# A change to a kernel

A Trainium2 kernel in Tile. Each change is traced through the code before it is run; then its result is given, and at the end why.

## The inputs

From the reference program:

~~~python
D_MODEL = 1024
BATCH = 1
SEQ = 256
DEPTH = 2
DEC_BATCH = 1
DEC_SEQ = 1024
PAST_LEN = 256
GRID_W = 64
N_EVEN = (DEPTH + 1) // 2
N_ODD = DEPTH // 2
EPS = 1e-6
ROPE_BASE = 10000.0
NEG_INF = -1e30
Q_BLOCK = 128
A_HEADS = 16
A_KV_HEADS = 4
A_HEAD_DIM = 64
A_WIDTH = A_HEADS * A_HEAD_DIM
A_KV_WIDTH = A_KV_HEADS * A_HEAD_DIM
WINDOW = 128
BLOCK = 128
B_HEADS = 4
B_HEAD_DIM = 256
B_WIDTH = B_HEADS * B_HEAD_DIM
B_CHUNK = 64
B_CONV = 3
C_HEADS = 16
C_NOPE = 64
C_ROPE = 32
C_VDIM = 64
C_Q_RANK = 384
C_KV_RANK = 256
C_WIDTH = C_HEADS * C_VDIM
AB_SIZES = [A_WIDTH, A_KV_WIDTH, A_KV_WIDTH, A_WIDTH, B_WIDTH, B_WIDTH, B_WIDTH, B_WIDTH, B_WIDTH, 4 * B_HEADS]
AB_IN = sum(AB_SIZES)
AB_SPLITS = [sum(AB_SIZES[:i + 1]) for i in range(len(AB_SIZES) - 1)]
C_SIZES = [C_Q_RANK, C_KV_RANK, C_ROPE, C_WIDTH]
C_IN = sum(C_SIZES)
C_SPLITS = [sum(C_SIZES[:i + 1]) for i in range(len(C_SIZES) - 1)]
kernel_name = "hybrid_dit_swa_mlstm_mla_step"
F32 = jnp.float32
~~~

The reference program's inputs, by name, type and shape:

~~~text
x_prompt: float32 [1, 256, 1024]
x_sample: float32 [1, 1024, 1024]
cache_a_k: float32 [1, 1, 256, 4, 64]
cache_a_v: float32 [1, 1, 256, 4, 64]
state_b_mem: float32 [1, 1, 2, 4, 256, 256]
state_b_norm: float32 [1, 1, 2, 4, 256]
state_b_max: float32 [1, 1, 2, 4]
cache_c_kv: float32 [1, 1, 256, 256]
cache_c_krope: float32 [1, 1, 256, 32]
c: float32 [1, 1024]
c_ctx: float32 [1024]
norm_g: float32 [2, 1024]
w_mod: float32 [2, 1024, 3072]
b_mod: float32 [2, 3072]
w_in_ab: float32 [1, 1024, 7696]
sink_a: float32 [1, 16]
conv_b: float32 [1, 3, 2048]
gate_bias_b: float32 [1, 16]
norm_b: float32 [1, 1024]
w_out_ab: float32 [1, 2048, 1024]
w_in_c: float32 [1, 1024, 1696]
q_norm_c: float32 [1, 384]
w_qb_c: float32 [1, 384, 1536]
kv_norm_c: float32 [1, 256]
w_kvb_c: float32 [1, 256, 2048]
w_out_c: float32 [1, 1024, 1024]
final_norm: float32 [1024]
~~~

## The kernel

This version passes the check below. Parts that the changes do not touch are left out, as marked.

~~~python
import itertools
from contextlib import ExitStack
from functools import partial
import numpy as np
import concourse.bass as bass
import concourse.tile as tile
from concourse import mybir
F32 = mybir.dt.float32
F32R = mybir.dt.float32r
BF16 = mybir.dt.bfloat16
AF = mybir.ActivationFunctionType
ALU = mybir.AluOpType
# ... lines 13 to 15 left out
D = 1024
TS = 1024
TP = 256
T = TS + TP
PAST = 256
NT = T // 128
KD = D // 128
# ... lines 23 to 28 left out
def _rope_tables(n_tok, width, grid_w=64, base=10000.0):
    half = width // 4
    f32 = np.float32
    freqs = np.power(f32(base), -(np.arange(half, dtype=f32) / f32(half))).astype(f32)
# ... lines 33 to 36 left out
    for ax in range(2):
        ang = (pos[ax][None, :] * freqs[:, None]).astype(f32)
        c, s = np.cos(ang), np.sin(ang)
        r = ax * 2 * half
        cos[r:r + half] = c
        cos[r + half:r + 2 * half] = c
        sin[r:r + half] = -s
        sin[r + half:r + 2 * half] = s
    reps = 128 // width
    return np.tile(cos, (reps, 1)), np.tile(sin, (reps, 1))
def _constants():
# ... lines 48 to 57 left out
    rst = np.ones((128, T), f32)
# ... lines 59 to 66 left out
class Kern:
# ... lines 68 to 74 left out
    def later(self, f, n=1):
        if self.flow:
            self.flow.later(f, n)
        else:
            f()
# ... lines 80 to 89 left out
    def t(self, pool, shape, dt, tag, bufs=None):
        return pool.tile(shape, dt, tag=tag, name=self.nm(tag), **({"bufs": bufs} if bufs else {}))
    def set_psum(self, **banks):
        for p in getattr(self, "psum", {}).values():
            p.release()
# ... lines 95 to 104 left out
    def psT(self):
        return self.bank("T")
# ... lines 107 to 113 left out
def body(tc, I, O, dbg=None, stop_at=None):
    K = Kern(tc, I, O, dbg)
    with ExitStack() as ctx:
        K.const = ctx.enter_context(tc.tile_pool(name="const", bufs=1))
        K.dram = ctx.enter_context(tc.tile_pool(name="dram", bufs=1, space=DRAM))
        K.left = lambda n: tc.alloc_tile_pool(name=n, bufs=1, side="left", reuse_waits="tile")
        K.right = lambda n: tc.alloc_tile_pool(name=n, bufs=1, side="right", reuse_waits="tile")
        K.set_psum(S=6, T=2)
# ... lines 122 to 125 left out
def pipelined(gens, ahead):
    waiting = []
    for g in gens:
        for use in g:
            waiting.append(use)
            if len(waiting) > ahead:
                waiting.pop(0)()
            yield
    for use in waiting:
        use()
class Flow:
    def __init__(self):
        self.now, self.due = 0, {}
    def later(self, f, n):
        self.due.setdefault(self.now + n, []).append(f)
# ... lines 141 to 143 left out
    def drain(self):
        while self.due:
# ... lines 146 to 151 left out
    K.small = small
    K.ident = small[:, 0, :]
    K.mbf = c.tile([128, 3, 128], BF16, tag="mbf", name="mbf")
# ... lines 155 to 159 left out
    K.vpad = unit[:, 1:5].rearrange("p (a e) -> p a e", a=2)
    K.sel = [unit[:, 1:3], unit[:, 0:2]]
    K.mhalf = c.tile([128, 1], F32, tag="mhalf", name="mhalf")
    nc.vector.memset(K.mhalf, -0.5)
def setup_cond(K, sp):
    nc, c = K.nc, K.const
    K.condT = c.tile([128, 16], F32, tag="condT", name="condT")
# ... lines 167 to 177 left out
    K.gcol = c.tile([128, 16], F32, tag="gcol", name="gcol")
# ... lines 179 to 182 left out
    K.dma(brow, K.I["b_mod"][0, 0:2 * D].rearrange("(k p) -> k p", p=128))
    K.bcol = sp.tile([128, 16], F32, tag="bcol", name="bcol")
# ... lines 185 to 188 left out
    K.modd = [K.t(K.dram, [2, 3 * D], F32, f"modd{l}") for l in range(2)]
    K.A = [None, None]
    K.Bm = [None, None]
def mod_load(K, pool, k):
    ws = []
    for i in range(2):
        w = K.t(pool, [128, KD, 128], F32, "wm", 4)
        f = slice(i * D + k * 128, i * D + (k + 1) * 128)
        K.dma(w, K.I["w_mod"][0, :, f].rearrange("(k p) f -> p k f", p=128))
        ws.append(w)
    return ws
def mod_start(K, pool, k, ws):
    nc, l, c = K.nc, 0, K.const
    if k == 0:
        K.A[l], K.Bm[l] = [c.tile([128, 2, 8], F32, tag=f"{n}{l}", name=f"{n}{l}") for n in "AB"]
# ... lines 204 to 207 left out
    rows = K.t(pool, [2, 256], F32, "mrow", 3)
    nc.scalar.mul(rows, ps[0:2, 0:256], 0.5)
    def columns():
        pc = K.ps()
        for i in range(2):
            K.tr(pc[:, 2 * i:2 * i + 2], rows[:, i * 128:(i + 1) * 128])
        nc.vector.tensor_scalar(K.Bm[l][:, :, k], pc[:, 0:2], K.bcol[:, k:k + 1], None, ALU.add)
        nc.vector.tensor_scalar(K.A[l][:, :, k], pc[:, 2:4], K.bcol[:, 8 + k:9 + k], K.gcol[:, k:k + 1],
                                ALU.add, ALU.mult)
    return columns
def mod_ab(K, l, mv):
    nc, c = K.nc, K.const
    A = c.tile([128, 2, 8], F32, tag=f"A{l}", name=f"A{l}")
    B = c.tile([128, 2, 8], F32, tag=f"B{l}", name=f"B{l}")
    for cd in range(2):
        nc.vector.tensor_copy(B[:, cd, :], mv[:, cd, 0, :])
        nc.vector.scalar_tensor_tensor(A[:, cd, :], mv[:, cd, 1, :], 1.0, K.gcol[:, l * 8:(l + 1) * 8],
                                       ALU.add, ALU.mult)
    K.A[l], K.Bm[l] = A, B
def mod_steps(K, p, blocks, ahead, width=512):
# ... lines 228 to 230 left out
    def ask():
        if parts:
# ... lines 233 to 235 left out
            asked.append(w)
# ... lines 237 to 246 left out
    late = None
    for l, f in blocks:
        acc = K.t(p, [128, 2, width], F32, "macc", 2)
        for k in range(KD):
# ... lines 251 to 258 left out
            if late and k == 5:
                late()
                late = None
            yield
        late = partial(total, l, f, acc)
    if late:
        late()
class DenseBlock:
    def __init__(self, K, wp, cols, fn, bufs, width, src="w_in_ab"):
        self.K, self.wp, self.cols, self.fn, self.bufs, self.width = K, wp, cols, fn, bufs, width
        self.src, self.w, self.wf, self.when, self.asked = K.I[src][0], [], [], [], 0
        self.parts = 2
    def ask(self):
        K, F, a = self.K, sum(n for _, n in self.cols), 2 * self.asked
        wf = K.t(self.wp, [128, 2, self.width], F32, "wf", 2)[:, :, 0:F]
        o = 0
        for c0, n in self.cols:
            K.dma(wf[:, :, o:o + n], self.src[a * 128:(a + 2) * 128, c0:c0 + n].rearrange("(k p) f -> p k f", p=128))
            o += n
        self.asked += 1
        self.wf.append(wf)
    def split(self):
        K, F, wf = self.K, sum(n for _, n in self.cols), self.wf.pop(0)
        for k in range(2):
            wh, wl = [K.t(self.wp, [128, self.width], F32R, n, int(2 * self.bufs))[:, 0:F] for n in ("wh", "wl")]
            K.nc.scalar.copy(wh, wf[:, k])
            K.nc.gpsimd.tensor_sub(wl, wf[:, k], wh.bitcast(F32))
            self.w.append((wh, wl))
    def load(self):
        while len(self.w) < KD:
            if self.asked < KD // 2 and len(self.wf) < 2:
                self.ask()
            else:
                self.split()
    def run(self):
        units = self.fn(self.w)
        if self.K.pairs:
            for half in range(2):
                for u in units[0:2]:
                    u.products(half, 2)
                    yield u.cost / 2
            units = units[2:]
        for u in units:
            n = u.cost * (1 if self.K.pairs else self.parts)
            for i in range(n):
                u.products(i, n)
                yield u.cost / n
class Unit:
    def __init__(self, K, w, fs, F, h, l, done, across):
        self.K, self.w, self.fs, self.F, self.h, self.l, self.done, self.across = K, w, fs, F, h, l, done, across
        self.n = F if across else h.shape[2]
        self.cost = 2 if self.n == 512 else 1
    def products(self, part, n):
        K = self.K
        if not part:
            self.ps = K.ps()
        for k in range(part * KD // n, (part + 1) * KD // n):
# ... lines 316 to 319 left out
        if part == n - 1:
# ... lines 321 to 328 left out
def weave(main, n, side, total, lag=0):
    spent = 0
    for i in range(n):
        next(main, None)
        while spent * n < (i + 1 - lag) * total:
            spent += next(side, total)
    for _ in side:
        pass
class Dense:
# ... lines 338 to 342 left out
    def stream(self, n, step=0):
        for _ in range(n):
            b = self.blocks.pop(0)
            b.load()
            if self.blocks:
                self.blocks[0].load()
            for cost in b.run():
                self.t += cost if step else 0
                while step and self.t >= step:
                    next(self.mods, None)
                    self.t -= step
                yield cost
    def units(self, n):
        for _ in range(n):
            b = self.blocks.pop(0)
            b.load()
            yield from b.run()
    def pump(self, now):
# ... lines 361 to 363 left out
        if b.asked < KD // 2 and len(b.wf) < 2:
            b.ask()
            b.when.append(now + 3)
        if b.wf and len(b.w) < 2 * b.bufs - KD and now >= b.when[0]:
            b.when.pop(0)
            b.split()
def mod_cols(K, l, sp):
    nc = K.nc
    rows = K.t(sp, [32, 128], F32, "modrow", 1)
    for a in range(2):
        K.dma(rows[a * 16:(a + 1) * 16, :], K.modd[l][a, 0:2 * D].rearrange("(k p) -> k p", p=128))
    ps = K.psT()
    K.tr(ps[:, 0:32], rows)
# ... lines 377 to 379 left out
def gate_rows(K, p, l):
    return [gate_row(K, p, l, cd, f"gate{cd}") for cd in range(2)]
def gate_row(K, p, l, cd, tag="gate"):
    t = K.t(p, [128, D], F32, tag, 1)
    K.dma(t, K.modd[l][cd:cd + 1, 2 * D:3 * D].to_broadcast([128, D]))
# ... lines 385 to 392 left out
def hT_chunk(K, l, ci, xs_tiles, tmp_pool):
# ... lines 394 to 396 left out
    A, B = K.A[l], K.Bm[l]
    for k in range(KD):
# ... lines 399 to 402 left out
        nc.vector.tensor_scalar(t[:, 0:N], ps[:, 0:N], A[:, cd, k:k + 1], B[:, cd, k:k + 1], ALU.mult, ALU.add)
# ... lines 404 to 407 left out
def xT_tile(K, x, xT):
    for a in range(0, KD, 4):
# ... lines 410 to 412 left out
        dst, src = xT[:, a:a + 4, :], ps.rearrange("p (k t) -> p k t", k=4)
        if a:
            K.nc.vector.tensor_copy(dst, src)
        else:
            K.nc.scalar.copy(dst, src)
def xT_mod(K, l, ci, k, t):
# ... lines 419 to 421 left out
    nc.vector.tensor_scalar(t, t, K.A[l][:, cd, k:k + 1], K.Bm[l][:, cd, k:k + 1], ALU.mult, ALU.add)
    nc.scalar.copy(hh, t)
    (nc.gpsimd if (k + ci) % 2 else nc.vector).tensor_sub(hl, t, hh.bitcast(F32))
def norm_x(K, pool, x, bufs=5):
    nc = K.nc
    xs = K.t(pool, [128, D], F32, "xs", bufs)
    ss = K.t(pool, [128, 1], F32, "xss", 4)
    nc.scalar.activation(xs, x, AF.Square, accum_out=ss)
    r = rstd_of(K, pool, ss, D, EPS, "xr")
    nc.vector.tensor_scalar(xs, x, r[:, 0:1], None, ALU.mult)
    return xs
def x_src(K, tt):
    if tt < 8:
        return K.I["x_sample"][0, tt * 128:(tt + 1) * 128, :]
    return K.I["x_prompt"][0, (tt - 8) * 128:(tt - 7) * 128, :]
# ... lines 437 to 440 left out
def rope(K, pool, ps, P, tok0, N, tab, rot, eng=None):
# ... lines 442 to 449 left out
def split_out(K, pool, src, P, N, scale, dh, dl, eng=None):
# ... lines 451 to 462 left out
def rope_split(K, pool, ps, t0, N, scale, dh, dl):
# ... lines 464 to 471 left out
    def add():
        nc.vector.tensor_add(t, t, s)
        split = partial(split_to, K, pool, t, 128, N, scale, dh, dl)
        K.later(split) if K.spread else split()
    K.later(first) if K.spread else first()
def split_to(K, pool, src, P, N, scale, dh, dl, l=None):
# ... lines 478 to 491 left out
def vsplit_out(K, pool, src, ng, dst):
# ... lines 493 to 497 left out
    K.dma(dst, t)
def silu2_out(K, pool, ps, N, dst, tag="sz_th"):
# ... lines 500 to 502 left out
    def gate():
        nc.vector.scalar_tensor_tensor(th, th, 1.0, ps[:, 0:N], ALU.add, ALU.mult)
        K.later(lambda: K.dma(dst, th if len(dst.shape) == 2 else th.rearrange("p (c t) -> p c t", t=128)))
    K.later(gate) if K.spread else gate()
def layer_ab(K):
    nc, I = K.nc, K.I
    left, right = K.left, K.right
# ... lines 510 to 513 left out
    d["qh"], d["ql"] = [[dram([256, T], F32R, f"q{s}{g}") for g in range(4)] for s in "hl"]
    d["sza"] = [dram([256, T], F32, f"sza{g}") for g in range(4)]
    d["aT"] = [dram([KD, 128, 128], F32, f"aT{t}") for t in range(NT)]
    d["bT"] = [dram([KD, 128, 128], F32, f"bT{t}") for t in range(NT)]
# ... lines 518 to 521 left out
    hp = right("hT0")
    K.hTh, K.hTl = [], []
    for ci, (t0, N) in enumerate(CHUNKS):
        K.hTh.append(hp.tile([128, KD, N], F32R, tag=f"hh{ci}", name=f"hTh{ci}"))
        K.hTl.append(hp.tile([128, KD, N], F32R, tag=f"hl{ci}", name=f"hTl{ci}"))
    wp = K.wp = right("w0")
    sp = left("start")
    setup_cond(K, sp)
    def load_x(tt):
        x = K.t(sp, [128, D], F32, "xin", 6)
        K.dma(x, x_src(K, tt))
        ss = K.t(sp, [128, 1], F32, "xss", 4)
        jk = K.t(sp, [128, D], BF16, "xjk", 1)
        nc.scalar.activation(jk, x, AF.Square, accum_out=ss)
        r = rstd_of(K, sp, ss, D, EPS, "xr")
# ... lines 537 to 539 left out
    mods = [(0, 2 * D + f) for f in range(0, D, 512)] + [(1, f) for f in range(0, 2 * D, 512)]
    blocks = [DenseBlock(K, wp, [(O_VA, 256), (O_G, 16)], partial(a_values, K, gt), 6, 272)]
    dense = Dense(blocks)
    xT = [sp.tile([128, KD, N], F32, tag=f"xT{ci}", name=f"xT{ci}") for ci, (_, N) in enumerate(CHUNKS)]
    done, ready, late = [], [], []
    def start_x(tt):
        x = load_x(tt)
        ci, i = chunk_of(tt)
        def rest():
            xT_tile(K, x, xT[ci][:, :, i * 128:(i + 1) * 128])
            if i == CHUNKS[ci][1] // 128 - 1:
                ready.append(ci)
# ... lines 552 to 554 left out
    def start_mod(k):
        ws = mod_load(K, sp, k)
        fin = mod_start(K, sp, k, ws)
        def rest():
            fin()
            done.append(k)
            for ci in ready:
# ... lines 562 to 564 left out
    for n, a in enumerate("mxmxmxmxmxmxmxmxxx"):
        late.append(start_x(next(xs)) if a == "x" else start_mod(next(ks)))
        if n == 12:
            blocks[0].load()
        if len(late) > 2:
            late.pop(0)()
    for f in late:
        f()
    sp.release()
    gp = left("gates")
    tp = right("scr")
    K.ring = tp
    K.cvp = right("conv")
    for h in range(4):
        blocks += b_proj(K, wp, tp, h)
    blocks.append(DenseBlock(K, wp, [(O_KA, 256)], partial(a_keys, K), 6, 272))
    qs, zs = zip(*[a_proj(K, wp, g) for g in range(4)])
    blocks += [qs[0], zs[0], qs[1], zs[1], qs[2], qs[3], zs[2], zs[3]]
    zs[3].parts = 4
    mp = left("mod")
    dense.mods = mod_steps(K, mp, mods[0:2], 4)
    K.tp = gtp = left("gtmp")
    dense.run(1, 1)
    weave(gates(K, gp, gtp, gt), 5, dense.stream(1, 1), 10)
    for _ in dense.mods:
        pass
    gtp.release()
    mp.release()
    mp = left("mod1")
    dense.mods = mod_steps(K, mp, mods[2:], 4)
    dense.run(3, 0.9)
    for _ in dense.mods:
        pass
    mod_cols(K, 1, mp)
    mp.release()
    K.tp = tp
    K.y1 = [K.t(K.dram, [128, D], F32, f"y1_{t}") for t in range(NT)]
    K.y2 = [K.t(K.dram, [128, D], F32, f"y2_{t}") for t in range(NT)]
# ... lines 603 to 622 stand in the diff
    with K.tc.manual_schedule():
        K.pairs = True
        beside_memory(K, bp, dense, 23, 230)
        K.pairs, K.spread = False, True
# ... lines 627 to 638 stand in the diff
    p = left("wo2")
    wt = load_wout(K, p, w, range(2, 8))
    for _ in steps:
        pass
    while opened:
        opened.pop().release()
    hp = K.hp1 = right("hT1")
    K.hTh, K.hTl = [], []
    for ci, (t0, N) in enumerate(CHUNKS):
        K.hTh.append(hp.tile([128, KD, N], F32R, tag=f"hh{ci}", name=f"h1Th{ci}"))
        K.hTl.append(hp.tile([128, KD, N], F32R, tag=f"hl{ci}", name=f"h1Tl{ci}"))
    wp = K.w1 = right("w1")
    sp = right("cst")
    K.cblocks = c_blocks(K)
    K.cblocks[0].load()
    xst = []
    for tt in range(NT):
        if tt in (0, 8):
            gate = gate_row(K, p, 0, tt // 8)
        y = out_tile(K, p, [(d["aT"][tt], 2, 5), (d["aT"][tt], 5, 8)], wt, gate, K.y1[tt], 3)
        K.dma(K.y2[tt], y)
        xst.append(norm_x(K, sp, y, 4))
        ci, i = chunk_of(tt)
        if i == CHUNKS[ci][1] // 128 - 1:
            hT_chunk(K, 1, ci, xst, sp)
            xst = []
    sp.release()
    p.release()
def place_wout(K, p, src, wt, stage, halves, lag):
    def split(w, wf):
        wh, wl = w
        K.nc.scalar.copy(wh, wf)
        K.nc.gpsimd.tensor_sub(wl, wf, wh.bitcast(F32))
    for i, row, half in halves:
        if i == len(wt):
            ci, j = divmod(i, 4)
            if not j:
# ... lines 676 to 682 stand in the diff
def load_wout(K, p, src, ks, given=()):
    nc = K.nc
    K.wbufs = 2 * (len(ks) - len(given)) + (1 if len(ks) == 6 else 2)
    out = []
    def split(i, wf, half=None):
        wh, wl, wf = [t if half is None else t[:, half * 512:half * 512 + 512] for t in (*out[i], wf)]
        nc.scalar.copy(wh, wf)
        (nc.gpsimd if K.flow or i % 3 else nc.vector).tensor_sub(wl, wf, wh.bitcast(F32))
    def begin(i, wf):
        out.append(given[i] if i < len(given) else [K.t(p, [128, D], F32R, "w", K.wbufs) for _ in range(2)])
        if K.flow:
            split(i, wf, 0)
            K.later(partial(split, i, wf, 1))
        else:
            split(i, wf)
    for i, k in enumerate(ks):
        wf = K.t(p, [128, D], F32, "w", K.wbufs)
        def ask(i=i, k=k, wf=wf):
            K.dma(wf, src[k * 128:(k + 1) * 128, :])
            K.later(partial(begin, i, wf), 4)
        K.later(ask, 1 + 3 * i)
    return out
def out_tile(K, p, srcs, wt, gate, res, nk, each=None, xb=1, fast=False):
    nc = K.nc
    x = K.t(p, [128, D], F32, "o_x", xb)
    K.dma(x, res)
    y = K.t(p, [128, D], F32, "w", K.wbufs)
    parts = []
    for src in srcs:
        n = sum(src[i + 2] - src[i + 1] for i in range(0, len(src), 3))
        a = K.t(p, [128, nk, 128], F32, "o_a", 2)[:, 0:n, :]
# ... lines 714 to 718 left out
        ah = K.t(p, [128, nk, 128], F32R, "o_ah", 2)[:, 0:n, :]
        al = K.t(p, [128, nk, 128], F32R, "o_al", 2)[:, 0:n, :]
# ... lines 721 to 724 left out
    for n in range(2):
        sl = slice(n * 512, (n + 1) * 512)
        ps = K.ps()
        for i, ((ah, al), (wh, wl)) in enumerate(zip(parts, wt)):
# ... lines 729 to 731 left out
        nc.vector.tensor_mul(y[:, sl], ps, gate[:, sl])
# ... lines 733 to 736 left out
def a_values(K, gt, wt):
# ... lines 738 to 750 left out
    return [unit_N(K, wt, 272, tt, partial(done, tt)) for tt in range(NT)]
def a_keys(K, wt):
# ... lines 753 to 787 left out
    return [unit_T(K, wt, j * 128, ci, partial(done, j, ci)) for j in range(2) for ci in range(3)]
def a_sinks(K, ap):
    nc = K.nc
    K.sink = ap.tile([128, 16], F32, tag="sink", name="sink")
    K.dma(K.sink, K.I["sink_a"].to_broadcast([128, 16]))
def a_proj(K, wp, g):
    d = K.d
    def plain(ps, N, dh, dl):
        split_to(K, K.tp, ps, 128, N, None, dh, dl, l=K.sc(K.tp, [128, 512], F32R, "so_l"))
    def q_done(ci, j, ps):
        t0, N = CHUNKS[ci]
        dst = [d[s][g][j * 128:(j + 1) * 128, t0:t0 + N] for s in ("qh", "ql")]
        K.later(partial(rope_split, K, K.tp, ps, t0, N, None, *dst) if ci < 2 else partial(plain, ps, N, *dst))
# ... lines 801 to 803 left out
    def units(done):
        return lambda wt: [unit_T(K, wt, j * 128, ci, partial(done, ci, j)) for ci in range(3) for j in range(2)]
    q, z = units(q_done), units(z_done)
    return [DenseBlock(K, wp, [(o + g * 256, 256)], f, 6, 272) for o, f in ((O_QA, q), (O_ZA, z))]
class Attention:
    ORDER = (0, 1, 2, 8, 3, 4, 5, 9, 6, 7)
    LEAD = 12
    def __init__(self, K, ap):
        self.K, self.ap = K, ap
        self.kk = [ap.tile([128, 1792], F32R, tag=f"att_k{s}", name=f"att_k{s}") for s in "hl"]
        self.V = ap.tile([128, 14, 128], F32R, tag="att_v", name="att_v")
        self.G = [Group(self, g, b) for g in range(4) for b in self.ORDER]
# ... lines 816 to 822 left out
        self.end = t
# ... lines 824 to 829 left out
        at = lambda tick, f: self.ask.setdefault(tick, []).append(f)
        for n, G in enumerate(self.G):
            at(self.G[n - 1].s0 if n else 0, G.load)
            at(G.t1 - 3, G.load_gate)
        last = lambda g, bs, f: max([f(G) + 1 for G in self.G if G.g == g and G.b in bs], default=0)
        for g in range(4):
            for n, (part, bs, gone) in enumerate((("a", range(5), 1), ("c", range(8), 2), ("b", range(3, 8), 1),
                                                  ("p", (8, 9), 1))):
                at(last(g - gone, bs, lambda G: G.s0 + 3) or 3 * n // 2, partial(self.load_k, g, part))
                at(last(g - gone, bs, lambda G: G.t1 + 2) or 3 + 3 * n // 2, partial(self.load_v, g, part))
    def span(self, g, part):
        return {"a": (0, 0, 4), "b": (4, 4, 4), "c": (8, 8 + 2 * (g % 2), 2), "p": (10, 12, 2)}[part]
    def load_k(self, g, part):
        src, dst, n = [128 * x for x in self.span(g, part)]
        r = (g % 2) * 64
        for t, nm in zip(self.kk, ("kh", "kl")):
            for half in range(2):
                self.K.dma(t[half * 64:half * 64 + 64, dst:dst + n], self.K.d[nm][g // 2][r:r + 64, src:src + n])
    def load_v(self, g, part):
        src, dst, n = self.span(g, part)
        self.K.dma(self.V[:, dst:dst + n, :], self.K.d["vhl"][src:src + n, :, g, :].rearrange("i p d -> p i d"))
    def run(self, pump, extra):
        K, flow = self.K, self.K.flow
        for i in range(self.end + 5):
# ... lines 854 to 864 left out
            if i in self.use:
                G, k = self.use[i]
                G.turn(k)
                G.split(k)
# ... lines 869 to 886 left out
class Group:
    def __init__(self, A, g, b):
        self.A, self.g, self.b = A, g, b
# ... lines 890 to 899 left out
        self.P, self.D = {}, {}
    def load(self):
        K, d, g, b = self.A.K, self.A.K.d, self.g, self.b
        self.q = K.t(self.A.ap, [128, 4, 128], F32R, "att_q", 2)
        for half, nm in enumerate(("qh", "ql")):
            K.dma(self.q[half * 64:half * 64 + 64], d[nm][g][:, b * 128:(b + 1) * 128].rearrange("(h d) t -> d h t", d=64))
    def load_gate(self):
        K, d, g, b = self.A.K, self.A.K.d, self.g, self.b
        self.sz = K.t(self.A.ap, [128, 2, 128], F32, "att_z", 2)
        K.dma(self.sz, d["sza"][g][:, b * 128:(b + 1) * 128].rearrange("(j p) t -> p j t", p=128))
    def scores(self, h):
        K, (kh, kl), b, off, c0 = self.A.K, self.A.kk, self.b, self.off, self.c0
        S = self.D[h] = K.t(K.psum["D"], [128, 1024], F32, "D")
# ... lines 913 to 922 left out
    def peak(self, h):
        K, ap, S = self.A.K, self.A.ap, self.D[h]
# ... lines 925 to 931 left out
    def exp(self, h):
        P, nm, den = self.P[h // 2]
        i = slice(h % 2, h % 2 + 1)
        self.A.K.nc.scalar.activation(P[:, h % 2, 0:self.w + 1], self.D[h][:, self.off:769], AF.Exp,
                                      bias=nm[:, i], accum_out=den[:, i])
    def normal(self, pr):
        P, _, den = self.P[pr]
        nc = self.A.K.nc
        nc.vector.reciprocal(den, den)
        for i in range(2):
            pv = P[:, i, 0:self.w]
            nc.gpsimd.tensor_scalar(pv, pv, den[:, i:i + 1], 1.0, ALU.mult, ALU.mult)
    def turn(self, k):
        K, o = self.A.K, k * 128
        self.T = K.bank("mm")
        for h in range(4):
            K.tr(self.T[:, h * 128:(h + 1) * 128], self.P[h // 2][0][:, h % 2, o:o + 128])
    def split(self, k):
        K, ap = self.A.K, self.A.ap
        ph, pl = [K.t(ap, [128, 512], F32R, n, 2) for n in ("att_ph", "att_pl")]
        K.nc.scalar.copy(ph, self.T)
        K.nc.vector.tensor_sub(pl, self.T, ph.bitcast(F32))
        self.D[k, "p"] = ph, pl
    def weighted(self, k):
        K, kb = self.A.K, self.kbs[k]
        if k == 0:
            self.av = K.psV()
        ph, pl = self.D[k, "p"]
        K.mm(self.av, self.A.V[:, kb, :], ph, k == 0, False)
        K.mm(self.av, self.A.V[:, kb, :], pl, False, k == len(self.kbs) - 1)
    def out(self):
        K, nc, sz = self.A.K, self.A.K.nc, self.sz
        v = self.av.rearrange("p (j r t) -> p j r t", j=2, r=2)
        o = K.t(self.A.ap, [128, 2, 128], F32, "att_o", 2)
        nc.scalar.mul(o[0:64], v[64:128, :, 0, :], 0.5)
        nc.scalar.mul(o[64:128], v[0:64, :, 1, :], 0.5)
        nc.vector.scalar_tensor_tensor(o[0:64], v[0:64, :, 0, :], 0.5, o[0:64], ALU.mult, ALU.add)
        nc.vector.scalar_tensor_tensor(o[64:128], v[64:128, :, 1, :], 0.5, o[64:128], ALU.mult, ALU.add)
        def gated():
# ... lines 971 to 1002 stand in the diff
                m = src[x + 2] - src[x + 1]
                K.dma(a[:, o:o + m, :], src[x][src[x + 1]:src[x + 2]].rearrange("k p t -> p k t"))
# ... lines 1005 to 1035 stand in the diff
        for n, k in [(n, k) for n in range(2) for k in range(2 * nk)]:
            if not k:
                ps[n] = K.ps()
            sl = slice(n * 512, (n + 1) * 512)
            (ah, al), (wh, wl) = T[i]["s"][k // nk], wt[k]
            h, l = ah[:, k % nk, :], al[:, k % nk, :]
            K.mm(ps[n], h, wh[:, sl], k == 0, False)
            K.mm(ps[n], h, wl[:, sl], False, False)
            K.mm(ps[n], l, wh[:, sl], False, k == 2 * nk - 1)
            if n and k % nk == nk - 1:
                K.later(partial(split, i + 1, k // nk))
            if k == 2 * nk - 1:
                K.later(partial(taken, i, n, ps[n]))
            yield
def gates(K, pp, gp, gt):
    nc, I = K.nc, K.I
    cw = gp.tile([48, 128], F32, tag="cwr", name="cwr")
    K.dma(cw, I["conv_b"][0].rearrange("j (k p) -> (j k) p", p=128))
    K.cw = pp.tile([128, 3, 16], F32, tag="cw", name="cw")
    ps = K.psT()
    K.tr(ps[:, 0:48], cw)
    pv = ps[:, 0:48].rearrange("p (j k) -> p j k", j=3)
    nc.vector.tensor_scalar(K.cw[:, :, 0:8], pv[:, :, 0:8], 0.5, None, ALU.mult)
    nc.vector.tensor_scalar(K.cw[:, :, 8:16], pv[:, :, 8:16], 1.0 / 32, None, ALU.mult)
    nb = gp.tile([8, 128], F32, tag="nbr", name="nbr")
    K.dma(nb, I["norm_b"].rearrange("a (k p) -> (a k) p", p=128))
    K.nb = pp.tile([128, 8], F32, tag="nb", name="nb")
    ps = K.psT()
    K.tr(ps[:, 0:8], nb)
    nc.vector.tensor_scalar(K.nb, ps[:, 0:8], 0.5, None, ALU.mult)
    n0 = gp.tile([16, 128], F32, tag="n0r", name="n0r")
    K.dma(n0, I["state_b_norm"][0, 0].rearrange("d h (j p) -> (d h j) p", p=128))
    K.n0 = pp.tile([128, 2, 4, 2, 2], F32, tag="n0", name="n0")
    K.n1 = pp.tile([128, 2, 4, 2], F32, tag="n1", name="n1")
# ... lines 1070 to 1106 left out
    LI = gp.tile([36, T], F32, tag="LI", name="LI")
    LF = gp.tile([36, T], F32, tag="LF", name="LF")
    for src, dst in ((GI, LI), (GF, LF)):
        yield
        for c0, n in ((0, 4), (4, 4), (8, 2)):
# ... lines 1112 to 1114 left out
            nc.scalar.copy(dst[:, c0 * 128:(c0 + n) * 128], ps[0:36, 0:n * 128])
    rst = gp.tile([36, T], F32, tag="rst", name="rst")
# ... lines 1117 to 1121 left out
    B = gp.tile([36, T], F32, tag="gB", name="gB")
    M = gp.tile([36, T], F32, tag="gM", name="gM")
# ... lines 1124 to 1128 left out
    for lo, hi, ini in ((0, TS, True), (TS, T, False)):
        for rows, rev in ((f, False), (b, True)):
            v = [X[rows, lo:hi] for X in (M, LF, LI)]
            if rev:
                v = [X[:, ::-1] for X in v]
            nc.vector.tensor_tensor_scan(v[0], v[1], v[2], m0[rows, :] if ini else 0.0, ALU.add, ALU.max)
    O = K.O["new_state_b_max"]
    K.dma(O[0, 0, 0:1, :].rearrange("a h -> h a"), M[f, T - 1:T])
# ... lines 1137 to 1177 left out
    K.w0 = pp.tile([128, 2, 4, NT], F32, tag="w0b", name="w0b")
# ... lines 1179 to 1181 left out
    yield
    K.cols = []
    for nm, src in (("cv", v), ("cws", ws), ("cem", M)):
# ... lines 1185 to 1189 left out
        K.cols.append(col)
def b_proj(K, wp, tp, h):
    nc, d = K.nc, K.d
    def qk_block(qk, wt):
        pre = [[], []]
        return [unit_T(K, wt, j * 128, ci, lambda ps, ci=ci, j=j: K.later(partial(taken, pre[j], ps, ci, qk, j)))
                for j in range(2) for ci in range(3)]
    def taken(pre, ps, ci, qk, j):
        N = CHUNKS[ci][1]
        p = K.sc(tp, [128, 516], F32, "cpre")
        pre.append(p)
# ... lines 1201 to 1227 left out
    def by_token(f):
        return lambda wt: [unit_N(K, wt, 256, tt, lambda ps, tt=tt: K.later(partial(f, ps, tt))) for tt in range(NT)]
# ... lines 1230 to 1239 left out
    def z_block(wt):
        if h == 3:
            K.cvp.release()
# ... lines 1243 to 1250 left out
        return [unit_T(K, wt, j * 128, ci, partial(done, ci, j)) for ci in range(3) for j in range(2)]
    return [DenseBlock(K, wp, [(o + h * 256, 256)], f, 6, 272) for o, f in
            ((O_QB, partial(qk_block, 0)), (O_KB, partial(qk_block, 1)), (O_VB, by_token(v_split)), (O_OB, by_token(o_tanh)), (O_ZB, z_block))]
class Visit:
    STEPS = ((-7, "load"), (-6, "load_keys"), (-5, "load_scores"), (-5, "load_state"), (-4, "load_other"),
# ... lines 1256 to 1258 left out
             (1, "update"), (6, "gated"), (-3, "decay"), (-2, "decay_split"), (-2, "state_split"), (-1, "split"),
             (1, "normal"), (2, "mixed"), (3, "rms"), (4, "scaled"))
    def __init__(self, K, bp, h, st, kept, c, dr, sample, first, last, other, turn=False):
        self.K, self.bp, self.h, self.st, self.kept = K, bp, h, st, kept
# ... lines 1263 to 1268 left out
    def load(self):
        K, d, h, c, dr = self.K, self.K.d, self.h, self.c, self.dr
        bc = lambda x, n: x.unsqueeze(0).to_broadcast([128, n, 128])
        if self.other or not self.turn:
            self.X = K.t(self.bp, [128, 1028], F32R, "in", 4)
            a = 0 if self.other else 256
            K.dma(self.X[:, a:], d["in"][h][c][:, a:])
            if self.turn:
                self.kept[c] = self
        if self.other:
            self.um = K.t(self.bp, [128, 2, 128], F32, "um", 3)
            K.dma(self.um, bc(d["g"][h, c, dr, 0:2], 2))
        if not self.zero:
            self.wi = K.t(self.bp, [128, 1, 128], F32, "wi", 3)
            K.dma(self.wi, bc(d["g"][h, c, dr, 2:3], 1))
    def part(self, o):
        return self.K.d["st"][self.h][self.c][:, o:o + 256]
    def load_keys(self):
        if not self.other and not self.turn and self.renew:
            self.km = self.K.t(self.bp, [128, 256], F32, "km", 3)
            self.K.dma(self.km, self.part(0))
# ... lines 1290 to 1294 left out
        K, I, h, dr = self.K, self.K.I, self.h, self.dr
# ... lines 1296 to 1299 left out
    def load_other(self):
        if not self.other and not self.turn:
            self.ho = self.K.t(self.bp, [128, 256], F32, "ho", 3)
            self.K.dma(self.ho, self.part(256))
    def load_gate(self):
        if not self.other:
            self.tho = self.K.t(self.bp, [128, 256], F32, "tho", 3)
            self.K.dma(self.tho, self.part(512))
    def load_silu(self):
        if not self.other:
            self.sz = self.K.t(self.bp, [128, 256], F32, "sz", 3)
            self.K.dma(self.sz, self.part(768))
    def masked(self):
        K, nc = self.K, self.K.nc
# ... lines 1314 to 1318 left out
        K, nc = self.K, self.K.nc
# ... lines 1320 to 1335 left out
        K, nc, c, um = self.K, self.K.nc, self.c, self.um
# ... lines 1337 to 1355 left out
    def split(self):
        K, nc = self.K, self.K.nc
# ... lines 1358 to 1370 left out
        K = self.K
# ... lines 1372 to 1391 left out
        K, nc, c = self.K, self.K.nc, self.c
# ... lines 1393 to 1403 left out
        K, nc, out = self.K, self.K.nc, self.H
# ... lines 1405 to 1440 left out
    def keep_keys(self):
        if self.other and not self.turn and self.keyed:
            self.K.dma(self.part(0), self.km)
# ... lines 1444 to 1446 left out
    def keep_out(self):
        if self.other and not self.turn:
            self.K.dma(self.part(256), self.ho)
# ... lines 1450 to 1454 left out
    def store(self):
        if not self.other:
            self.K.dma(self.K.d["bT"][self.c][2 * self.h:2 * self.h + 2].rearrange("j p t -> p j t"),
# ... lines 1458 to 1471 left out
def beside_memory(K, bp, dense, n, total):
    vs = [v for h in range(4) for v in visits(K, bp, h)]
    flow = K.flow
    units, spent = dense.units(n), 0
    lead = -min(o for o, _ in Visit.STEPS)
    slots = lead + 2 * len(vs) + max(o for o, _ in Visit.STEPS)
    for s in range(slots):
        flow.now = s
        for o, name in Visit.STEPS:
            i, odd = divmod(s - lead - o, 2)
# ... lines 1482 to 1484 left out
        while spent * slots < (s + 1) * total:
            spent += next(units, total)
        dense.pump(s)
# ... lines 1488 to 1494 left out
def c_blocks(K):
    d = K.dc = {}
    dram = lambda shape, dt, n: K.t(K.dram, shape, dt, n)
    d["qr"] = [[dram([128, T], F32R, f"cqr{s}{j}") for j in range(4)] for s in range(2)]
    d["kr"] = [dram([32, 1536], F32R, f"ckr{s}") for s in range(2)]
    d["sz"] = [dram([128, T], F32, f"csz{j}") for j in range(8)]
    d["aT"] = [dram([KD, 128, 256], F32, f"caT{c}") for c in range(5)]
    def z_block(z, wt):
# ... lines 1503 to 1505 left out
        return [unit_T(K, wt, j * 128, ci, partial(done, ci, j)) for ci in range(3) for j in range(2)]
    def u_block(b, wt):
        return [unit_N(K, wt, (384, 288)[b], tt, partial(latent, K, b, tt)) for tt in range(NT)]
# ... lines 1509 to 1511 left out
def latent(K, b, tt, ps):
# ... lines 1513 to 1522 left out
    if b and tt >= 8:
        rows = slice((tt - 8) * 128, (tt - 7) * 128)
        K.dma(K.O["new_cache_c_krope"][0, 0, rows, :], u[:, 256:288])
        cko = K.t(p, [128, 256], F32, "cko", 1)
        nc.vector.tensor_mul(cko, u[:, 0:256], K.kvb)
        K.dma(K.O["new_cache_c_kv"][0, 0, rows, :], cko)
# ... lines 1529 to 1537 left out
def kv_latent(K, ci, dst):
    t0, N = CHUNKS[ci] if ci < 3 else (0, 256)
    c, o = ((0, 0), (1, 0), (2, 256), (2, 0))[ci]
    for k in range(2):
# ... lines 1542 to 1545 left out
        split_sb(K, pt[:, 0:N], *[t[c][:, k, o:o + N] for t in dst], scale=None if ci == 3 else K.ncol[:, 3 + k:4 + k])
# ... lines 1547 to 1555 left out
        split_to(K, K.cu2, ps, P, N, None, dh, dl, l=K.t(K.cu2, [128, 512], F32, "rp_t", 2))
# ... lines 1557 to 1567 left out
def split_sb(K, src, h, l, scale=None):
# ... lines 1569 to 1575 left out
def layer_c(K):
    nc, I, d = K.nc, K.I, K.dc
    left, right = K.left, K.right
    lq = left("latq")
    whole = [K.t(lq, [128, 3, T], F32R, "cq", 2) for _ in range(2)]
    cq = K.cq = [[t[:, :, o:o + n] for o, n in CHUNKS] for t in whole]
    cu = left("cu")
    K.szp = right("szp")
# ... lines 1584 to 1587 left out
    K.kvb = cu.tile([128, 256], F32, tag="kvb", name="kvb")
    K.dma(K.kvb, I["kv_norm_c"].to_broadcast([128, 256]))
    K.rtab = cu.tile([128, 2, TS], F32, tag="rtabc", name="rtabc")
    K.cc = cu.tile([128, 2, 288], F32, tag="cc", name="cc")
    dense = Dense(K.cblocks)
# ... lines 1593 to 1595 left out
    dense.run(1)
# ... lines 1597 to 1601 left out
    dense.mods = mod_steps(K, cm, [(1, 2 * D + f) for f in range(0, D, 256)], 4, 256)
    dense.run(3, 0.8)
    for _ in dense.mods:
        pass
    cm.release()
    K.szp.release()
    p = K.cu2 = left("cu2")
# ... lines 1609 to 1616 left out
    K.u = {}
    K.behind = {(0, 5): [partial(q_latent, K, 0)], (0, 9): [partial(q_latent, K, 1)], (1, 1): [partial(q_latent, K, 2)]}
    for n in range(8):
        K.behind[1, n + 2] = [partial(q_rope, K, wr, n % 4, n // 4)]
    K.behind[1, 5].append(partial(k_rope, K, 0))
    K.behind[1, 9].append(partial(k_rope, K, 1))
    dense.run(2)
    K.w1.release()
    K.hp1.release()
# ... lines 1626 to 1637 left out
    p.release()
    cu.release()
    ap = C.ap = left("catt")
# ... lines 1641 to 1649 left out
    K.set_psum(S=3, T=3, V=1, mm=1)
# ... lines 1651 to 1653 left out
    def start_fin():
        for pool in (sets[1], sets[0], wp, lp):
            pool.release()
        p = fin["p"] = right("fin")
        more = [K.t(lq, [128, 3, D], F32R, "cq", 2) for _ in range(2)]
        fin["w"] = load_wout(K, p, I["w_out_c"][0], range(KD), [[t[:, k, :] for t in more] for k in range(3)])
        fin["fn"] = p.tile([128, D], F32, tag="fn", name="fn")
        K.dma(fin["fn"], I["final_norm"].unsqueeze(0).to_broadcast([128, D]))
    def out(tt):
        p = fin["p"]
        if tt in (0, 8):
            fin["gate"] = gate_row(K, p, 1, tt // 8)
        src = d["aT"][tt // 2][:, :, (tt % 2) * 128:(tt % 2) * 128 + 128]
        dst = K.O["y_sample"][0, tt * 128:(tt + 1) * 128] if tt < 8 else K.O["y_prompt"][0, (tt - 8) * 128:(tt - 7) * 128]
# ... lines 1668 to 1670 left out
        y = out_tile(K, p, [(src, 0, 4), (src, 4, 8)], fin["w"], fin["gate"], K.y2[tt], 4, square, fast=tt == NT - 1)
        nc.vector.tensor_add(ss[:, 2:3], ss[:, 0:1], ss[:, 1:2])
        r = rstd_of(K, p, ss[:, 2:3], D, EPS, "fr")
        for n in range(0, D, 512):
            sl = slice(n, n + 512)
            nc.vector.scalar_tensor_tensor(y[:, sl], y[:, sl], r[:, 0:1], fin["fn"][:, sl], ALU.mult, ALU.mult)
            K.dma(dst[:, sl], y[:, sl])
# ... lines 1678 to 1680 left out
    K.ps = K.psS
    for tt in range(4, NT):
        out(tt)
    fin["p"].release()
    ap.release()
    lq.release()
class Mla:
    SLOTS = ((3, 4, 5), (0, 1, 2), (3, 5, 0), (4, 6, 1), (0, 2, 4), (3, 5, 1), (4, 6, 3), (0, 2, 1))
    def __init__(self, K, wp, cq, ckv):
        self.K, self.wp, self.cq, self.ckv = K, wp, cq, ckv
# ... lines 1691 to 1693 left out
    def add_set(self, pool):
        K, kr, n = self.K, self.K.dc["kr"], len(self.KV)
# ... lines 1696 to 1701 left out
        self.KV.append(keys)
    def add_values(self, *pools):
        n = 0
        tiles = []
        for pool, k in zip(pools, (3, 4)):
# ... lines 1707 to 1709 left out
    def add_queries(self, pool):
        K = self.K
        for c, (_, N) in enumerate(CHUNKS):
# ... lines 1713 to 1716 left out
            self.Q.append(t)
    def weights(self, p):
        K, wp, nc = self.K, self.wp, self.K.nc
# ... lines 1720 to 1731 left out
        K, wp, nc = self.K, self.wp, self.K.nc
# ... lines 1733 to 1741 left out
    def spread(self, ps, dst, cols):
        for par in range(2):
            r = slice(par * 64, par * 64 + 64)
            split_sb(self.K, ps[r], *[t[r, cols] for t in dst[par]])
    def keys(self, p, c):
        ps = self.K.ps()
        products(self.K, ps, self.w[p][1], [t[c] for t in self.ckv], 2)
        self.spread(ps, self.KV[p % 2], slice(c * 512, (c + 1) * 512))
    def values(self, q, c, i):
        K = self.K
# ... lines 1752 to 1760 left out
        K, (t0, N) = self.K, CHUNKS[ci]
# ... lines 1762 to 1778 left out
    def pair(self, p, fill):
        n = 0
        for _ in self.scores(p):
            self.ahead += 1
            if self.ahead > 6 and self.use_step():
                next(self.use)
            while fill and fill[0][0] <= n:
                fill.pop(0)[1]()
            n += 1
    def finish(self):
        while self.use_step():
            next(self.use)
        self.tail()
    def use_step(self):
        if next(self.use) == "empty":
# ... lines 1794 to 1796 left out
    def scores(self, p):
        K, nc, ap, keys = self.K, self.K.nc, self.ap, self.KV[p % 2]
        for t0, par in ((t0, par) for t0 in range(0, T, 256) for par in range(2)):
            sample = t0 < TS
            ci = t0 // 512
            rows = slice(0, 128 if par else 96)
            Q, KK = [t[rows] for t in self.Q[ci][par]], [t[rows] for t in keys[par]]
# ... lines 1804 to 1806 left out
            def part(bank, bo, b, k0, n):
# ... lines 1808 to 1814 left out
            def finish(b):
                st = K.t(ap, [128, 8], F32, "cst", 4)
                nm, wt, dw, rd = st[:, 0:1], st[:, 1:4], st[:, 4:7], st[:, 7:8]
                if sample:
                    nc.vector.tensor_reduce(nm, mx[:, b, :], AX.X, ALU.min)
                    nc.scalar.activation(wt, mx[:, b, :], AF.Exp, bias=nm, scale=-1.0)
# ... lines 1821 to 1864 left out
    def uses(self):
        K, nc = self.K, self.K.nc
        pending = None
        o = sz = None
        while True:
# ... lines 1870 to 1878 left out
            kb0, nk = (0, 10) if t0 < TS else (10, 2)
# ... lines 1880 to 1916 left out
def kernel(**inputs):
# ... lines 1918 to 1926 left out
    for n, shape in _OUTS:
        O[n] = nc.dram_tensor(f"out_{n}", shape, F32, kind="ExternalOutput").ap()
# ... lines 1929 to 1932 left out
~~~

## The check

Each version is built for the chip and then run in the instruction-level simulator with its race detector on. The run must end, and the outputs must be finite and agree with the reference within bounds. A version can fail by a data race, a semaphore race, a deadlock, NaN or inf, wrong values, a read of memory that it has not written, or a refusal by the build. The simulator fills memory that was never written with NaN and refuses most reads of bytes that still belong to an earlier tile. Tile gives a tile its slot at its first write; tiles of one tag take their slots in the order in which the code first writes them, while other ready work may be reordered; a deadlock over slots is found when the kernel is built. The race detector takes semaphore waits and drains, with what follows from them, as order. Queue order serves between TensorE's matmuls and transposes, except in the row-tile case below; on another engine it does not order a compute instruction's write after an earlier compute instruction's read, whatever the distance. It also counts as data races, when nothing orders them, two engines on one PSUM bank and 32-partition quadrant, reads included; two matmuls from different row tiles of one tiling mode into one bank and quadrant; and two Pool instructions in which different Q7 cores both read or both write the same 16 partitions, the cores being counted from each operand's start partition. A wait on an engine's compute instruction covers its earlier compute instructions. Most reads of SBUF or PSUM bytes last written under another tensor's name are refused, padding included.

## Change 1, to the kernel above

~~~diff
--- before.py
+++ after.py
@@ -603,20 +603,21 @@
     w = I["w_out_ab"][0]
     opened = [hp]
     wt, rows = [], [8, 9, 10, 11, 12, 13, 14, 15, 0, 1]
+    gate, pools = {}, []
+    steps = out_steps(K, pools, Attention.ORDER, wt, lambda tt: gate[0 if tt < 8 else 1], lambda tt: x_src(K, tt),
+                      lambda tt: ((d["bT"][tt], 0, 5), (d["bT"][tt], 5, 8, d["aT"][tt], 0, 2)), lambda tt: K.y1[tt])
     def release():
         for pool in (stage, tp, wp):
             pool.release()
         K.ring = None
         p = right("wo1")
         opened.append(p)
-        gate = {}
+        pools.append(p)
         def late():
             gate[0], gate[1] = gate_rows(K, p, 0)
         K.later(late, 8)
-        steps = out_steps(K, p, Attention.ORDER, wt, lambda tt: gate[0 if tt < 8 else 1], lambda tt: x_src(K, tt),
-                          lambda tt: ((d["bT"][tt], 0, 5), (d["bT"][tt], 5, 8, d["aT"][tt], 0, 2)), lambda tt: K.y1[tt])
         next(steps)
-        return steps, place_wout(K, hp, w, wt, p, [(i, rows[i], half) for half in range(2) for i in range(6, 10)], 4)
+        return place_wout(K, hp, w, wt, p, [(i, rows[i], half) for half in range(2) for i in range(6, 10)], 4)
     K.set_psum(S=3, mm=3, T=2)
     bp = left("mls")
     K.flow = Flow()
@@ -627,12 +628,13 @@
         bp.release()
         gp.release()
         K.set_psum(D=2, mm=3, V=1)
-        ap = left("att")
-        a_sinks(K, ap)
         K.rpool.release()
         stage = right("raw")
-        steps = beside_attention(K, ap, dense, place_wout(K, hp, w, wt, stage, [(i, rows[i], half) for i in range(6)
-                                                                                  for half in range(2)], 3), release)
+        ap = left("att")
+        pools.append(ap)
+        a_sinks(K, ap)
+        beside_attention(K, ap, dense, steps, place_wout(K, hp, w, wt, stage, [(i, rows[i], half) for i in range(6)
+                                                                               for half in range(2)], 3), release)
     K.flow = None
     ap.release()
     K.set_psum(S=5, T=3)
@@ -676,7 +678,7 @@
                 new = [K.t(p, [128, KD * CHUNKS[ci][1] // D, D], F32R, f"h{s}{ci}") for s in "hl"]
                 wt += [[t[:, m, :] for t in new] for m in range(KD * CHUNKS[ci][1] // D)]
         sl = slice(half * 512, half * 512 + 512)
-        wf = K.t(stage, [128, 512], F32, "wraw", 4)
+        wf = K.t(stage, [128, 512], F32, "wraw", lag - 1 if lag < 4 else lag)
         K.dma(wf, src[row * 128:(row + 1) * 128, sl])
         K.later(partial(split, [t[:, sl] for t in wt[i]], wf), lag)
         yield
@@ -971,32 +973,36 @@
             nc.gpsimd.tensor_mul(o, o, sz)
             K.later(lambda: K.dma(K.d["aT"][self.b][2 * self.g:2 * self.g + 2].rearrange("j p t -> p j t"), o))
         K.later(gated)
-def beside_attention(K, ap, dense, place, release):
+def beside_attention(K, ap, dense, steps, place, release):
     A = Attention(K, ap)
-    units, spent, steps, left = dense.units(2), 0, None, 160
+    units, spent, left = dense.units(2), 0, 160
     lead = A.LEAD + 1
     n = lead + 42
-    asks = [*range(lead + 17, lead + 41, 2), *range(lead + 43, lead + 47), *range(lead + 48, lead + 56, 2)]
+    late = [n + 1, n + 2, n + 3, n + 4, n + 6, n + 7, n + 9, n + 10]
+    asks = [*range(lead + 17, lead + 41, 2), *late]
+    ready = [*[0] * 5, n + 4, *[t + 4 for t in late[0:4]], *[0] * 6, *[t + 4 for t in late[4:8]]]
     def extra(i):
-        nonlocal spent, steps, left, place
+        nonlocal spent, left, place
         while spent < 20 and spent < max(3, (i + 1) * 10 / lead if i < lead else 10 + (i + 1 - lead) / 4):
             spent += next(units, 20)
+        if i == n - 6:
+            next(steps)
         if i == n:
-            steps, place = release()
+            place = release()
         if i in asks:
             next(place)
-        while i > n + 5 and left > 160 * (A.end - i) / (A.end - n - 5):
+        while i >= n - 1 and left > 160 * (A.end - i) / (A.end - n + 1) and (left <= 140 or i >= ready[160 - left]):
             next(steps)
             left -= 1
     A.run(dense.pump, extra)
     K.flow.drain()
-    return steps
-def out_steps(K, p, tts, wt, gate, res, srcs, dst, nk=5):
+def out_steps(K, pools, tts, wt, gate, res, srcs, dst, nk=5):
     nc, tts = K.nc, list(tts)
     T = [dict(tt=tt, a={}, s={}) for tt in tts]
     def load(i, part):
         if i < len(T):
-            a = T[i]["a"][part] = K.t(p, [128, nk, 128], F32, "o_a", 2)
+            a = T[i]["a"][part] = K.t(pools[0], [128, nk, 128], F32, "o_a0", 1) if i + part == 0 else \
+                K.t(pools[1], [128, nk, 128], F32, "o_a", 2)
             o = 0
             src = srcs(T[i]["tt"])[part]
             for x in range(0, len(src), 3):
@@ -1005,31 +1011,34 @@
                 o += m
     def load_res(i):
         if i < len(T):
-            T[i]["x"] = K.t(p, [128, D], F32, "o_x", 1)
+            T[i]["x"] = K.t(pools[1], [128, D], F32, "o_x", 1)
             K.dma(T[i]["x"], res(T[i]["tt"]))
     def split(i, part):
         if i < len(T):
-            T[i]["s"][part] = [K.t(p, [128, nk, 128], F32R, n, 2) for n in ("o_ah", "o_al")]
+            T[i]["s"][part] = [K.t(pools[0], [128, nk, 128], F32R, n + "0", 1) if i + part == 0 else
+                               K.t(pools[1], [128, nk, 128], F32R, n, 2) for n in ("o_ah", "o_al")]
             half(i, part, 0)
     def half(i, part, n):
         ks = slice(n * (nk // 2), nk if n else nk // 2)
         a, (ah, al) = T[i]["a"][part][:, ks], [t[:, ks] for t in T[i]["s"][part]]
         nc.scalar.copy(ah, a)
         nc.gpsimd.tensor_sub(al, a, ah.bitcast(F32))
-        K.later(lambda: load(i + 1, part) if n else half(i, part, 1))
+        K.later(lambda: half(i, part, 1) if not n else load(i + 1, part) if i + part else None)
     def taken(i, n, ps):
         t, sl = T[i], slice(n * 512, (n + 1) * 512)
         if n == 0:
-            t["y"] = K.t(p, [128, D], F32, "o_y", 2)
+            t["y"] = K.t(pools[1], [128, D], F32, "o_y", 2)
         nc.vector.tensor_mul(t["y"][:, sl], ps, gate(t["tt"])[:, sl])
         nc.gpsimd.tensor_add(t["y"][:, sl], t["y"][:, sl], t["x"][:, sl])
         if n:
             K.later(lambda: (load_res(i + 1), K.dma(dst(t["tt"]), t["y"])))
     load(0, 0)
+    K.later(partial(split, 0, 0), 3)
+    yield
     load(0, 1)
-    K.later(partial(split, 0, 0), 3)
-    K.later(partial(split, 0, 1), 5)
-    K.later(partial(load_res, 0), 7)
+    load(1, 0)
+    K.later(partial(split, 0, 1), 3)
+    K.later(partial(load_res, 0), 5)
     yield
     for i in range(len(T)):
         ps = [None, None]
~~~

### Trace

1. Hunks in order.
- Lines 603-622: `out_steps` is built before `release` with a list `pools`; `release` appends `wo1` as `pools[1]` and returns only the second `place_wout`.
- Lines 627-638: `rpool.release()` and `right("raw")` move ahead of `left("att")`; `ap` becomes `pools[0]`.
- `place_wout`: slots of tag `wraw` become `lag - 1 if lag < 4 else lag`, so 2 for lag 3 and 4 for lag 4.
- `beside_attention`: new `late`, `asks`, `ready`; a `next(steps)` at `n - 6`; matmul steps start at `n - 1`.
- `out_steps`: tile (0,0) takes new tags `o_a0`, `o_ah0`, `o_al0` in `ap`; the other tiles go to `pools[1]`; a second prologue `yield`; `load(1, 0)` moves into the prologue.

2. Ticks. `lead = 13`, `n = 55`. `late = [56,57,58,59,61,62,64,65]`. First asks: `range(30, 54, 2)` = 30, 32, …, 52, twelve asks, matching six rows times two halves. `ready` has 5+1+4+6+4 = 20 entries: k 0-4 at 0, k 5 at 59, k 6-9 at 60-63, ten to fifteen at 0, sixteen to nineteen at 65, 66, 68, 69. The index `160 - left` is read only while `left > 140`, so it stays within 0-19.

3. Can two `wraw` slots serve lag 3? Load j is issued at tick 30+2j and its split at 33+2j. Load j+2 takes the slot of load j and is issued at 34+2j, one tick after that split. First trip: load 0 at 30, load 1 at 32, split 0 at 33, load 2 at 34. Middle: split 5 at 43, load 7 at 44. Last: load 11 at 52 takes the slot of load 9, split at 51; split 11 runs at 55. The readers `scalar.copy(wh, wf)` and `gpsimd.tensor_sub` are always traced before the DMA that reuses their slot, so no slot wait points forward in a queue.

4. Does `stage.release()` at tick 55 come before split 11, also due at 55? The order of due callbacks and `extra` inside `Attention.run` is in lines left out. The passing code has the identical asks 30-52, lag 3 and `n = lead + 42`, so the diff leaves that relation untouched.

5. Second `place_wout`, four slots, lag 4. Loads at 56, 57, 58, 59 fill four slots; splits at 60, 61, 62, 63. Load at 61 reuses the slot split at 60, load at 62 the one split at 61, load at 64 the one split at 62, load at 65 the one split at 63. Every reuse follows its readers by at least one tick. Splits of the second halves fall at 65, 66, 68, 69, equal to `ready[16:20]`.

6. Does tile (0,0) read `bT` before it is written? At tick 49 `load(0, 0)` reads `d["bT"][0]` blocks 0-5, stored by `Visit.store` inside `beside_memory`, traced earlier. `split(0,0)` runs at 52 (`half` 0, columns 0:2) and 53 (`half` 1, columns 2:5). The DMA fills all five blocks, so `o_a0` is wholly written before either copy.

7. First matmuls at tick 54, n=0, k 0-4. They read `ah`, `al` of part 0, written at 52 and 53, and half 0 of `wt[0..4]`, whose splits are j = 0, 2, 4, 6, 8 at 33-49. The loop test at 54 is `160 > 160*(end-54)/(end-54)`, false, so nothing runs there; the first step is at 55. That is later still and covers the writes with room to spare.

8. Order of `next(steps)` calls. Call one at 49 ends at the first `yield`. Call two is in `release` at 55, before the `while` of the same tick, with `pools[1]` appended just above it. Had a loop step come at 54 it would have reached `pools[1]` too early, but step 7 shows that the comparison is an equality there; `160*x/x` is exact in floating point. Calls three onward are matmul steps, and the remainder is exhausted by `for _ in steps` in `layer_ab`.

9. Part 1 of tile 0. `load(0, 1)` at 55 reads `bT` 5-8 and `aT[0]` blocks 0-2, written by group g=0, b=0, the first group; the passing code issued this load at the same tick. `split(0,1)` runs at 58, columns 0:2, and 59, columns 2:5. k=5 needs column 0 and `wt[5]` half 0, split at 53; gate 59 is after both. k=6 at 60 needs column 1 and the `wt[6]` split due at 60. k=7 at 61 needs column 2 and a split due at 61.

10. Is the same-tick pairing of step 9 safe? It needs due callbacks to run before `extra` in a tick; those lines are left out. The printed evidence: `release` frees `stage` inside `extra(55)` while split 11, which reads a `stage` tile, is due at 55, and that version passes. This fits callbacks first. `wt[6]` exists from the ask at 56 at the latest.

11. Gate rows. `late` runs at 55+8 = 63. `taken(0, 0)` is queued after k=9, which waits for `ready[9] = 63`, so it runs at 64 or later and finds `gate[0]` set. `o_x` is loaded at 60. `taken(0,1)` follows step 19 at 69 or later.

12. Slot rotation of `o_a` (2). Writes: (0,1) and (1,0) at 55. `half(0,1,1)` at 59 queues `load(1,1)` at 60, reusing the slot of (0,1), whose readers are traced at 58-59. `load(2,0)` follows `half(1,0,1)` and reuses (1,0). For i+part = 0 the lambda returns None, so `load(1,0)` is issued once. Last tile: `load(10, ·)` is stopped by `i < len(T)`.

13. Rotation of `o_ah`/`o_al` (2). (0,1) takes slot A at 58. (1,0) takes slot B after step 14. (1,1) is queued after step 19, the last reader of (0,1), and reuses A. (2,0) follows n=1, k=4 of tile 1, the last reader of (1,0). Each reuse is traced behind its readers.

14. PSUM. `ps[0]` opens at 55 and is taken at 64 or later, a longer hold than before. The `mm` pool has three banks, shared with `Group.turn`. The dense units: 10 + (i-12)/4 reaches 20 at i=52, so the last unit is issued by 52; its deferred readers follow within a few ticks. `ps[1]` opens at step 10, not before 63, so two product banks plus one transpose bank make three. `turn` and `split` run in one tick, freeing the bank at once. Before `ps[1]` opens, the other two banks keep turning over while `ps[0]` is held.

15. Space. `ap` gains 3 × 5 × 128 × 4 = 7680 bytes per partition; `raw` loses 2 × 2048 = 4096. Net 3584 bytes while both live; `raw` is gone after 55, but so are `tp` and `wp`. The total cannot be formed from the printed lines. Moving `rpool.release()` earlier frees room before `att` is placed.

16. Engines. New copies go SBUF to SBUF on ScalarE and GpSimd with 128 partitions from partition 0, so each Q7 core keeps its own partitions. No GpSimd operand is in PSUM.

17. Weighing. No printed line shows a certain fault. Possible ones, in order: space in `att`, same-tick order at `ready`, bank pressure in `mm`. The riskiest new access is the DMA into the two-slot `wraw`, closed by `K.later(partial(split, …), lag)` placing each split one tick before the reuse. The forecast is a pass.

Verdict before the run: it passes the check (chance of passing: 66 in 100).

### Result

The version passed the check.

## Why change 1 passed

A near version read memory that it had not written, or went out of bounds:

~~~text
RuntimeError: Attempt to read data for sbuf tensor hh1_3205_15155 (id: 2524) accessed memory that's potentially conflicting with
  - hTh1_131 (line 525, 
~~~

From that version to this one:

~~~diff
--- before.py
+++ after.py
@@ -979,5 +979,7 @@
     lead = A.LEAD + 1
     n = lead + 42
-    asks = [*range(lead + 17, lead + 41, 2), *range(lead + 43, lead + 47), *range(lead + 48, lead + 56, 2)]
+    late = [n + 1, n + 2, n + 3, n + 4, n + 6, n + 7, n + 9, n + 10]
+    asks = [*range(lead + 17, lead + 41, 2), *late]
+    ready = [*[0] * 5, n + 4, *[t + 4 for t in late[0:4]], *[0] * 6, *[t + 4 for t in late[4:8]]]
     def extra(i):
         nonlocal spent, left, place
@@ -990,5 +992,5 @@
         if i in asks:
             next(place)
-        while i >= n - 1 and left > max(160 * (A.end - i) / (A.end - n + 1), 155 if i < n + 4 else 0):
+        while i >= n - 1 and left > 160 * (A.end - i) / (A.end - n + 1) and (left <= 140 or i >= ready[160 - left]):
             next(steps)
             left -= 1
~~~

The weakest place is the output matmuls reading weights that `place_wout` is still writing. By `divmod(i, 4)`, the high parts of `wt[4..7]` are views of one new tile of tag `hh1` in `hp`, over the bytes of `hTh1`. The first halves of `wt[6..9]` are asked at ticks 56-59 and, with lag 4, split at 60-63.

The near version held the steps only by `155 if i < n + 4 else 0`. From tick 59 the rate alone paced them, so a step could be traced ahead of the `split` that writes its weights. The message names `hh1_3205_15155` against `hTh1_131`. Rows 4 and 5 are split by tick 55, so the read is of `wt[6]` or `wt[7]`, likely a first half at 59 or 60; `A.end` is not printed. The rule comes from the check and the message: the simulator refuses most reads of SBUF or PSUM bytes last written under another tensor's name. On a chip the matmul would likely take old `hTh1` values as weights (not run).

The line that keeps it right is `(left <= 140 or i >= ready[160 - left])`. It holds steps 6-9 to ticks 60-63 and steps 16-19 to 65, 66, 68, 69, each `t + 4` of its ask in `late`, the tick of its split.

The trace in hindsight. Steps 5, 9 and 10 decided it by matching `ready` (60-63, then 65, 66, 68, 69) to the split ticks. Step 1 and the opening of step 7 put the first matmul steps at tick 54 (`n - 1`); the loop test is false there and the first step is at 55, as step 7 itself goes on to show. Step 17 named the two-slot `wraw` as the riskiest access; the near version's run points to the weight reads gated by `ready`, which step 17 ranked second among its doubts.

Steps 4 and 10 rested on left-out lines of `Attention.run`, step 14 on the unprinted `K.ps`, and step 15 had no space total. The pass settles, for the build and the simulator, the space in `att`, the same-tick order of split and step, and the banks of `mm`.

To carry over. When a change starts a rate-paced consumer earlier while its operands are still being written into a tile that reuses an older tile's slot, list for each early step the tick of the write it reads. Then find the condition that holds the step until that tick.
